# A change to a kernel

A Trainium2 kernel in raw Bass. Each change is traced through the code before it is run; then its result is given, and at the end why.

## The inputs

From the reference program:

~~~python
D_MODEL = 1024
BATCH = 1
SEQ = 256
DEPTH = 2
CHUNK = 64
N_A_LAYERS = DEPTH // 2
N_B_LAYERS = DEPTH - N_A_LAYERS
MIX_WIDTH = D_MODEL
MEM_TOKENS = 256
MEM_HEADS = 4
MEM_WIDTH = D_MODEL // 4
MEM_HEAD_DIM = MEM_WIDTH // MEM_HEADS
A_WIDTH = MIX_WIDTH - MEM_WIDTH
A_HEADS = 4
A_HEAD_DIM = A_WIDTH // A_HEADS
A_CONV = 4
B_HEAD_DIM = 64
B_HEADS = A_WIDTH // B_HEAD_DIM
B_WIDTH = B_HEADS * B_HEAD_DIM
BAND_CHUNKS = 9
BAND = BAND_CHUNKS * CHUNK
KV_PAD = BAND - CHUNK
MAX_REL = 128
REL_SIZE = MAX_REL + CHUNK
D_FF = ((8 * D_MODEL // 3 + 127) // 128) * 128
FFN_CONV = 3
A_IN = 4 * A_WIDTH + 2 * A_HEADS + MEM_WIDTH
B_IN = B_WIDTH + MEM_WIDTH
EPS = 1e-6
D_FF_2 = 2816
N_NORMS = 6
HEAD_DIM = 64
CONV_CH = 512
CONV_K = 31
SWA_HQ = 8
SWA_HKV = 2
SWA_G = SWA_HQ // SWA_HKV
WINDOW = 128
BLK = 128
FOX_H = 16
AB_IN = 2 * CONV_CH + SWA_HQ * HEAD_DIM + 2 * SWA_HKV * HEAD_DIM
AB_OUT = CONV_CH + SWA_HQ * HEAD_DIM
FOX_IN = 3 * FOX_H * HEAD_DIM + FOX_H
NEG = -1e30
def setup_inputs(seed=0):
    out = dict(first_inputs(seed))
    for name, value in second_inputs(seed + 1).items():
        if name != "x":
            out[name + "_2"] = value
    return out
def setup_inputs(seed=0):
    import zlib
    import numpy as np
    out = dict(_drawn_inputs(seed))
    spreads = {}
    factors = {'a_conv_b': 5.126, 'ffn_conv_b': 3.146, 'conv_ln_b_2': 3.628}
    for name, (base, spread) in spreads.items():
        noise = np.random.default_rng([zlib.crc32(name.encode()), seed]).standard_normal(out[name].shape)
        drawn = base * np.exp(spread * noise) if base else spread * noise
        out[name] = __import__('jax').numpy.asarray(drawn.astype(out[name].dtype))
    for name, factor in factors.items():
        out[name] = (out[name] * factor).astype(out[name].dtype)
    return out
~~~

## The kernel

This version passes the check below. Parts that the changes do not touch are left out, as marked.

~~~python
from contextlib import ExitStack
import concourse.bass as bass
from concourse import mybir
F32 = mybir.dt.float32
F32R = mybir.dt.float32r
BF16 = mybir.dt.bfloat16
ALU = mybir.AluOpType
ACT = mybir.ActivationFunctionType
AXX = mybir.AxisListType.X
P = 128
D = 1024
NCH = D // P
SEQ = 256
NTB = SEQ // P
HALF = 512
RING = 10
# ... lines 17 to 22 left out
FCH = DFF // P
A_WIDTH = 768
A_HEADS = 4
A_DH = A_WIDTH // A_HEADS
ACH = A_WIDTH // P
VA = A_DH + 1
DH = 64
# ... lines 30 to 34 left out
CONV_K = 31
# ... lines 36 to 38 left out
XW = 4 * (QUADS - 1) + SEQ
# ... lines 40 to 43 left out
CAUSAL = 3 * P
# ... lines 45 to 76 left out
ORDER = ["M0", "M1", "GQ", "VO0", "VO1", "VO2"] + [("ffn", 0)] + \
        ["VA", "VB"] + [("ffn", 1)] + [("ffn", 2)] + ["ABQ", "ABK", "GU0", "GU1"] + [("ffn", 3)] + [("ffn", 4)] + \
        ["FV0", "FVB", "FVA"] + [("ffn", 5)]
GI = {name: n for n, name in enumerate(ORDER)}
TI = {name: n for n, name in enumerate(g for g in ORDER if g not in
                                       ("VO0", "VO1", "VO2", "VA", "VB", "GU0", "GU1", "FVB", "FVA", "FV0"))}
OUT = {"a": (34, [6, 7, 0, 1, 2, 3, 4, 5], 2), "band": (128, [6, 7, 0, 1, 2, 3, 4, 5], 4),
       "swa": (282, [4, 5, 6, 7, 0, 1, 2, 3], 4), "fox": (446, [0, 1, 2, 3, 4, 5, 6, 7], 4)}
EVENTS = ["a", 0, "band", 1, 2, "swa", 3, 4, "fox", 5]
EV = {name: n for n, name in enumerate(EVENTS)}
POST = 4
FINAL = EV[1]
FREED = {}
# ... lines 90 to 123 left out
C_MIX, C_FFN, C_KV, C_FINAL, C_ACW, C_ACB, C_AHG = 0, 16, 32, 40, 48, 96, 108
C_NG2, C_LNG, C_LNB = 128, 224, 228
C_FCW = [256, 384]
C_FCB = [256 + 66, 384 + 66]
C_CW, C_CB = 512, 636
NORMS = {"a": (1, 1, 0, C_MIX), 0: (2, 2, 1, C_FFN), "kv": (3, 3, 2, C_KV), "band": (3, 4, 2, C_MIX + 8), "kv2": (3, 5, 2, C_KV),
# ... lines 130 to 155 left out
def build(nc, x, mem, norm_mix_g, norm_ffn_g, a_w_in, a_gate_b, a_conv_w, a_conv_b, a_head_g, a_w_out,
# ... lines 157 to 161 left out
    with ctx:
        def sb(name, shape, dt=F32):
            return ctx.enter_context(nc.sbuf_tensor(name, shape, dt))
        def sem(name):
            return ctx.enter_context(nc.semaphore(name))
        w_hi = sb("w_hi", [P, RING, SLOTE], F32R)
        with nc.sbuf_tensor("raw", [P, RING, SLOTE], F32) as raw:
# ... lines 169 to 172 left out
        with nc.sbuf_tensor("tk", [P, NTB, HALF], F32) as tk:
            pass
        hid_even = sb("hid_even", [P, 2, 2, SEQ], F32R)
        with nc.sbuf_tensor("stack_b", [P, 2 * HALF], F32) as stack_b:
# ... lines 177 to 179 left out
        with nc.sbuf_tensor("post_g", [P, D], F32) as post_g:
# ... lines 181 to 190 left out
        ident = sb("ident", [P, P])
# ... lines 192 to 210 left out
        emm = sb("emm", [P, NTB, A_HEADS])
        small = sb("small", [P, 2, 12])
        tap_w = sb("tap_w", [P, CCH, 4, QUADS])
        fold = sb("fold", [P, GRP])
# ... lines 215 to 220 stand in the diff
        with nc.sbuf_tensor("rowf", [P, CAUSAL], F32R) as rowf:
            pass
        misc = sb("misc", [P, 4 * CAUSAL])
        with nc.sbuf_tensor("aux", [P, B_HEADS * CAUSAL], F32) as aux:
# ... lines 225 to 232 left out
        e_sb = [aux[:, 3072:3072 + CAUSAL], aux[:, 3072 + CAUSAL:3840],
                tk[:, 0, 0:CAUSAL], tk[:, 1, 0:CAUSAL]]
# ... lines 235 to 276 left out
        conv_gate = [cv[:, 2 + b, :] for b in range(NTB)]
# ... lines 278 to 281 left out
        def act_part(part, c, b):
            return act_parts[:, part, c, b * P:(b + 1) * P]
# ... lines 284 to 303 left out
        def slot_size(t):
            return 4 * NARROW if t in NARROW_SLOTS else 2 * HALF
        two = [ctx.enter_context(nc.psum_tensor(f"two{j}", [P, 1024], F32)) for j in range(4)]
        bank = [two[j // 2][:, j % 2 * 512:(j % 2 + 1) * 512] for j in range(8)]
# ... lines 308 to 314 left out
        pj, tb, st = bank[4:6], bank[6:8], bank[3]
        num_at = [bank[6], bank[2], bank[6], bank[7]]
        def hm_turned(b, c):
            return (tb if c >= 3 else pj)[b][:, c % 3 * P:(c % 3 + 1) * P]
        place, before = {}, {}
        for phase, ways in WAYS.items():
            for n, way in enumerate(ways):
                earlier = [k for k in range(n) if ways[k] == way]
# ... lines 323 to 328 stand in the diff
        w_dn = sem("w_dn")
        pj_full = [sem(f"pj_full{b}") for b in range(NTB)]
        pj_free = [sem(f"pj_free{b}") for b in range(NTB)]
        t_full = [sem(f"t_full{b}") for b in range(NTB)]
# ... lines 333 to 335 left out
        ah = sem("ah")
        al = sem("al")
# ... lines 338 to 434 left out
        cv_var = sem("cv_var")
        cv_std = sem("cv_std")
        cv_z = sem("cv_z")
        cv_silu = sem("cv_silu")
# ... lines 439 to 444 stand in the diff
        stored = sem("stored")
        block = ctx.enter_context(nc.Block())
        def cols(c0, c=0, n=1):
            return par[:, c0 + c:c0 + c + n]
        @block.sync
        def _(sp):
            def slot_free(t):
                if t < RING:
                    return
                kind, n = FREED[t - RING]
                sp.wait_ge({"tm": w_tm, "pj": pj_full[1], "gu": gu_full, "fp": fp_full, "dn": w_dn, "acc": acc_full}[kind], n)
# ... lines 456 to 469 left out
            def ffn(f, w_gate, g0, w_up, u0, w_down, between=None):
                gv, uv = by_rows(w_gate), by_rows(w_up)
                for i in range(4):
                    t = FFN_AT[f] + i
                    slot_free(t)
                    dst = raw[:, t % RING, 0:2 * HALF].rearrange("p (k n) -> p k n", k=2)
                    sp.dma_start(dst[:, :, 0:FW], gv[:, 2 * i:2 * i + 2, g0:g0 + FW]).then_inc(landed[t % RING], 16)
                    sp.dma_start(dst[:, :, FW:2 * FW], uv[:, 2 * i:2 * i + 2, u0:u0 + FW]).then_inc(landed[t % RING], 16)
# ... lines 478 to 493 left out
            for half in range(2):
                sp.dma_start(mem_tok[:, 0, half * HALF:(half + 1) * HALF],
                             mem[0, 0:P, half * HALF:(half + 1) * HALF]).then_inc(mem_in[half], 16)
# ... lines 497 to 525 left out
            def load_relb(h):
                sp.wait_ge(acc_full, 4 * EV["a"] + 4)
# ... lines 528 to 546 left out
            for j in range(2):
                for i in range(4):
                    t = GROUPS[f"GU{j}"][0] + i
                    slot_free(t)
                    dst = raw[:, t % RING, 0:2 * HALF].rearrange("p (k n) -> p k n", k=2)
# ... lines 552 to 571 left out
            for b in range(NTB):
                for half in range(2):
                    sp.wait_ge(x_upd, 4 * EV[5] + 2 * b + half + 1)
                    sp.dma_start(out[0, b * P:(b + 1) * P, half * HALF:(half + 1) * HALF],
                                 x_tok[:, b, half * HALF:(half + 1) * HALF]).then_inc(stored, 16)
            sp.wait_ge(stored, 16 * 4)
        @block.gpsimd
        def _(pool):
            nc.gpsimd.memset(eps[:, 0:1], EPS)
            nc.gpsimd.memset(eps[:, 1:2], 4 * EPS)
            nc.gpsimd.memset(ident[:, :], 0.0).then_inc(ident_ready, 1)
# ... lines 583 to 638 left out
            pool.wait_ge(acc_full, 4 * EV["band"] + 4)
# ... lines 640 to 680 left out
            pool.wait_ge(w_dn, FREED[OUT["swa"][0] + 1][1])
# ... lines 682 to 686 left out
        def _(act):
            split = [0]
            def splits(upto):
                while split[0] <= min(upto, SLOTS - 1):
                    t = split[0]
                    act.wait_ge(landed[t % RING], LANDED[t])
                    n = slot_size(t)
                    nc.scalar.copy(w_hi[:, t % RING, 0:n], raw[:, t % RING, 0:n]).then_inc(hi_done, 1)
                    split[0] += 1
            def fetch_table(function):
                nc.scalar.activation(fetch[:, :], eps[:, 0:1], function)
            def moment_x(ni, b):
# ... lines 699 to 706 left out
                nc.scalar.activation(ssx[:, b:b + 1], ssx[:, b:b + 1], ACT.Sqrt, bias=eps[:, 0:1], scale=1.0 / D).then_inc(std_x, 1)
            def moment_h0(e, b):
                p, scale = e - POST, (1.0 if EVENTS[e] in OUT else 4.0) / D
                bias = eps[:, 0:1] if EVENTS[e] in OUT else eps[:, 1:2]
                act.wait_ge(acc_full, 4 * e + 2 * b + 1)
                gain = 1.0 if EVENTS[e] in OUT else rx[:, b:b + 1]
                nc.scalar.activation(junk[:, 0:HALF], acc[b][0], ACT.Square, scale=gain, accum_out=ssh[:, b, 0:1]).then_inc(sq_h, 1)
                act.wait_ge(sq_h, 4 * p + 2 * b + 1)
                nc.scalar.activation(msh[:, b:b + 1], ssh[:, b, 0:1], ACT.Identity, bias=bias, scale=scale).then_inc(sum_h, 1)
            def moment_h1(e, b):
                p, scale = e - POST, (1.0 if EVENTS[e] in OUT else 4.0) / D
                gain = 1.0 if EVENTS[e] in OUT else rx[:, b:b + 1]
                act.wait_ge(acc_full, 4 * e + 2 * b + 2)
                nc.scalar.activation(junk[:, HALF:D], acc[b][1], ACT.Square, scale=gain, accum_out=ssh[:, b, 1:2]).then_inc(sq_h, 1)
                act.wait_ge(sq_h, 4 * p + 2 * b + 2)
                act.wait_ge(sum_h, 2 * p + b + 1)
                nc.scalar.activation(msh[:, b:b + 1], ssh[:, b, 1:2], ACT.Sqrt, bias=msh[:, b:b + 1], scale=scale).then_inc(std_h, 1)
            def normed_hi(key, b, between=None):
                idx, inst, ni, col = NORMS[key]
                alone = b == 0 and ahead(idx)
                for c in range(NCH):
# ... lines 728 to 733 left out
                    nc.scalar.activation(act_part(0, c, b), x_turned(idx, b, c), ACT.Copy, scale=cols(col, c)).then_inc(ah, 1)
            def arrive(e, key, table, tail=True):
                first = OUT[EVENTS[e]][0] + NCH if EVENTS[e] in OUT else FFN_AT[EVENTS[e]] + 6 * STEPS
                ni = NORMS[key][2]
                fetch_table(ACT.Sqrt)
                def second_block():
                    if e >= POST:
                        moment_h1(e, 1)
                    if e == FINAL:
                        moment_x(N_FINAL, 1)
                if e >= POST:
                    moment_h0(e, 0)
                    moment_h1(e, 0)
                    moment_h0(e, 1)
                if e == FINAL:
                    moment_x(N_FINAL, 0)
                normed_hi(key, 0, second_block)
                splits(first + 3)
                moment_x(ni, 0)
                normed_hi(key, 1)
                if not tail:
                    return
                moment_x(ni, 1)
                splits(first + 5)
                if table:
                    fetch_table(table)
            def rx_ready(key, b):
                act.wait_ge(rx_done, 2 * NORMS[key][2] + b + 1)
            def whole(name, b):
                act.wait_ge(pj_full[b], GI[name] + 1)
            def ffn(f, conv):
                first = FFN_AT[f]
                def silu(b):
                    whole(("ffn", f), b)
                    rx_ready(f, b)
                    nc.scalar.activation(gate_t[b], pj[b][:, 0:FW], ACT.Silu, scale=rx[:, b:b + 1]).then_inc(ff_ga[b], 1)
# ... lines 770 to 772 left out
                def take(b):
# ... lines 774 to 776 left out
                    nc.scalar.copy(gu_t[b][:, FW:2 * FW], pj[b][:, FW:2 * FW]).then_inc(pj_free[b], 1)
# ... lines 778 to 799 left out
                for s in range(1, STEPS):
# ... lines 801 to 806 left out
                    if conv:
                        if n > 1:
                            act.wait_ge(ff_act, n - 1)
                        for k in range(2):
                            c = 2 * s + k
                            ins = nc.scalar.activation(gate_cv_all[:, k, :], gate_all[:, k, :], ACT.Identity,
                                                       bias=cols(C_FCB[f], c), scale=cols(C_FCW[f] + 2 * FCH, c))
# ... lines 814 to 825 left out
                    if s == LAST:
                        act.wait_ge(w_dn, FREED[down_slots(f, LAST - 2) + 1][1])
# ... lines 828 to 835 left out
            def turned(name, dst, b, n):
                act.wait_ge(t_full[b], TI[name] + 1)
                nc.scalar.copy(dst, tb[b][:, 0:n * P].rearrange("p (k t) -> p k t", k=n)).then_inc(t_free[b], 1)
            def exps(phase, n):
                kind, h, _ = PAIRS[phase][n]
                g = PAIR0[phase] + n
                sm = small[:, g % 2, :]
                act.wait_ge(h_max, g + 1)
                if g >= 2:
                    act.wait_ge(h_pt, g - 1)
                for half in range(2):
                    src = place[g][:, half * 512:] if kind.startswith("mem") else \
                        (s_band if kind == "band" else s_sb)[:, g % 2, half * CAUSAL:]
                    for b, (lo, hi) in enumerate(cuts(kind)):
                        c = 2 * half + b
                        ins = nc.scalar.activation(p_sb[:, g % 2, half * 512 + lo:half * 512 + hi], src[:, lo:hi], ACT.Exp,
                                                   bias=sm[:, c:c + 1], scale=DH ** -0.5, accum_out=sm[:, 4 + c:5 + c])
                if kind == "swa":
                    ins = nc.scalar.activation(sm[:, 8:12], sm[:, 8:12], ACT.Exp)
                ins.then_inc(h_exp, 1)
            def pt_copy(phase, n):
                kind, _, _ = PAIRS[phase][n]
                g, w = PAIR0[phase] + n, width(kind)
                act.wait_ge(h_pt, g + 1)
                if g >= 2:
                    act.wait_ge(h_o, g - 1)
                nc.scalar.copy(pt_sb[:, g % 2, :].rearrange("p (a n) -> p a n", a=2)[:, :, 0:w],
                               place[g][:, :].rearrange("p (a n) -> p a n", a=2)[:, :, 0:w]).then_inc(h_ptc, 1)
            def o_hi(phase, n):
                g, (kind, _, c) = PAIR0[phase] + n, PAIRS[phase][n]
                act.wait_ge(h_o, g + 1)
                nc.scalar.copy(out_whole(kind, c, 0), place[g][:, 0:SEQ]).then_inc(h_ohi, 1)
# ... lines 868 to 878 left out
            def log_sigmoid(n, k):
                act.wait_ge(gates_z, n)
                nc.scalar.activation(lf_sb[:, :, 0:k], za_sb[:, :, 0:k], ACT.Exp, scale=-1.0).then_inc(gates_e, 1)
                act.wait_ge(gates_e, 2 * n - 1)
                nc.scalar.activation(za_sb[:, :, 0:k], lf_sb[:, :, 0:k], ACT.Ln, bias=1.0).then_inc(gates_e, 1)
            act.wait_ge(ident_ready, 1)
            fetch_table(ACT.Sqrt)
            def mem_hi(b, half):
                act.wait_ge(xt_full, 2 * b + half + 1)
                nc.scalar.copy(act_parts[:, 0, 4 * half:4 * half + 4, b * P:(b + 1) * P],
                               acc[b][half].rearrange("p (k t) -> p k t", k=4)).then_inc(ah, 4)
# ... lines 890 to 911 left out
            def take_vo(j, b):
                name = f"VO{j}"
                whole(name, b)
                if j == 0:
                    nc.scalar.activation(vaug[:, b, 0:2, 0:A_DH], pj[b][:, 0:2 * A_DH].rearrange("p (h e) -> p h e", h=2), ACT.Copy,
                                         scale=rx[:, b:b + 1])
# ... lines 918 to 924 left out
                ins.then_inc(pj_free[b], 1)
            def last_tap(name):
                act.wait_ge(fp_taken, PI[name] + 1)
                for m in range(2):
                    c = a_chunk(name) + m
                    ins = nc.scalar.activation(qk[:, c, :], raw_qk[:, m, :], ACT.Identity, bias=cols(C_ACB, c),
                                               scale=cols(C_ACW + 3 * 12, c))
# ... lines 932 to 936 left out
            def exp_decay(h):
                act.wait_ge(ml_x, h + 1)
                nc.scalar.activation(e_sb[h], p_sb[:, h % 2, 0:CAUSAL], ACT.Exp).then_inc(ml_e, 1)
# ... lines 940 to 956 left out
            nc.scalar.activation(emm[:, :, :], emm[:, :, :], ACT.Exp, scale=-1.0).then_inc(gates_em, 1)
# ... lines 958 to 986 left out
            for b in range(NTB):
                act.wait_ge(pj_free[b], GI["VO1"] + 1)
            nc.scalar.activation(o_gate[:, :, 0:SEQ], o_gate[:, :, 0:SEQ], ACT.Sigmoid).then_inc(gate_open, 1)
# ... lines 990 to 993 left out
            def head_squares(stage):
# ... lines 995 to 1003 left out
                nc.scalar.activation(small[:, 1, 4 * stage:4 * stage + 4], small[:, 0, 4 * stage:4 * stage + 4], ACT.Sqrt,
                                     bias=eps[:, 0:1], scale=1.0 / A_DH).then_inc(ml_std, 1)
            def heads_hi(stage):
                for b in range(NTB):
                    act.wait_ge(ml_t, 2 * stage + b + 1)
                    for c in range(3 * stage, 3 * stage + 3):
                        nc.scalar.activation(act_part(0, c, b), hm_turned(b, c), ACT.Copy, scale=cols(C_AHG, c)).then_inc(ml_yhi, 1)
# ... lines 1011 to 1016 left out
            arrive(EV["a"], 0, ACT.Silu)
            ffn(0, True)
            arrive(EV[0], "kv", None, tail=False)
            def take_v(name, b, at, n):
                whole(name, b)
                rx_ready("kv", b)
                to_values(b, at, 0, n).then_inc(pj_free[b], 1)
            def hi_chunk(key, c, b):
                nc.scalar.activation(act_part(0, c, b), acc[b][c // 4][:, c % 4 * P:(c % 4 + 1) * P], ACT.Copy,
                                     scale=cols(NORMS[key][3], c)).then_inc(ah, 1)
            def band_hi(b):
                if b == 0:
                    whole("VA", 0)
# ... lines 1030 to 1037 stand in the diff
                for b in range(NTB):
# ... lines 1039 to 1046 stand in the diff
            take_v("VA", 1, 0, HALF)
            splits(119)
            exps("band", 0)
            splits(122)
            pt_copy("band", 0)
            splits(123)
            o_hi("band", 0)
# ... lines 1054 to 1057 left out
            exps("band", 1)
            splits(128)
            pt_copy("band", 1)
            splits(130)
            o_hi("band", 1)
            exps("band", 2)
            splits(131)
            exps("band", 3)
            splits(132)
            pt_copy("band", 2)
            exps("band", 4)
# ... lines 1069 to 1076 left out
            take_v("VB", 1, HALF, SEQ)
            o_hi("band", 4)
            exps("band", 5)
            splits(136)
            exps("band", 6)
            pt_copy("band", 5)
            splits(137)
            o_hi("band", 5)
            pt_copy("band", 6)
            exps("band", 7)
            splits(139)
            o_hi("band", 6)
            pt_copy("band", 7)
            splits(140)
            o_hi("band", 7)
            splits(141)
            arrive(EV["band"], 1, ACT.Silu)
# ... lines 1094 to 1105 stand in the diff
            def take_turned_u(c):
                act.wait_ge(u_full, c)
                nc.scalar.copy(cv[:, c, :], bank[2][:, 0:SEQ]).then_inc(u_taken[c], 1)
            def take_key(b):
                to_tkq("ABK", "swa", b, P)
                to_values(b, 0, P, P).then_inc(pj_free[b], 1)
            def conv_out(c):
                act.wait_ge(cv_pe, c + 1)
                nc.scalar.activation(cv[:, c, :], bank[4 + c][:, 0:SEQ], ACT.Identity, bias=cols(C_CB, c)).then_inc(cv_pe_out, 1)
            to_tkq("ABQ", "swa", 0).then_inc(pj_free[0], 1)
            splits(275)
            to_tkq("ABQ", "swa", 1).then_inc(pj_free[1], 1)
            splits(277)
            take_key(0)
            splits(278)
            take_key(1)
            splits(279)
# ... lines 1123 to 1148 stand in the diff
            o_hi("swa", 2)
            pt_copy("swa", 3)
            splits(289)
            o_hi("swa", 3)
            fetch_table(ACT.Sqrt)
# ... lines 1154 to 1160 left out
            nc.scalar.activation(rstd_c, bank[5][:, 0:SEQ], ACT.Sqrt, bias=eps[:, 0:1]).then_inc(cv_std, 1)
            for c in range(CCH):
                act.wait_ge(cv_z, c + 1)
                nc.scalar.activation(sqv[:, c, :], cv[:, c, :], ACT.Silu, bias=cols(C_LNB, c),
                                     scale=cols(C_LNG, c)).then_inc(cv_silu, 1)
# ... lines 1166 to 1168 left out
            arrive(EV["swa"], 3, ACT.Silu)
            ffn(3, False)
            arrive(EV[3], 4, ACT.Silu)
            ffn(4, False)
            arrive(EV[4], "fox", ACT.Exp)
            def take_values(name, at, b, n):
# ... lines 1175 to 1183 stand in the diff
            take_values("FVA", SEQ * 2, 0, NARROW)
            splits(432)
            take_values("FVA", SEQ * 2, 1, NARROW)
            splits(435)
# ... lines 1188 to 1204 stand in the diff
            for b in range(NTB):
                moment_h0(EV[5], b)
                moment_h1(EV[5], b)
        @block.vector
        def _(dve):
# ... lines 1210 to 1215 left out
            def splits(upto):
                while split[0] <= min(upto, SLOTS - 1):
                    t = split[0]
                    dve.wait_ge(hi_done, t + 1)
                    r, n = t % RING, slot_size(t)
                    nc.vector.tensor_tensor(w_lo[:, r, 0:n], raw[:, r, 0:n], w_hi[:, r, 0:n], ALU.subtract).then_inc(lo_done, 1)
                    split[0] += 1
            def root_x(ni, b):
                dve.wait_ge(std_x, 2 * ni + b + 1)
                nc.vector.reciprocal(rx[:, b:b + 1], ssx[:, b:b + 1]).then_inc(rx_done, 1)
            def rx_ready(key, b):
                dve.wait_ge(rx_done, 2 * NORMS[key][2] + b + 1)
            def normed_lo(key, b, halves=(0, 1)):
                idx, inst, ni, col = NORMS[key]
                for half in halves:
                    dve.wait_ge(ah, 16 * inst + 8 * b + 4 * half + 4)
# ... lines 1232 to 1272 left out
            def arrive(e, key, tail=True):
                first = OUT[EVENTS[e]][0] + NCH if EVENTS[e] in OUT else FFN_AT[EVENTS[e]] + 6 * STEPS
                ni = NORMS[key][2]
                residual(e, 0)
                if e == FINAL:
                    final_norm(0)
                if e < POST:
                    residual(e, 1)
                else:
                    gained(e, 1, 0)
                normed_lo(key, 0, [0])
                if e == FINAL:
                    final_norm(1)
                if e >= POST:
                    gained(e, 1, 1)
                    added(e, 1)
                normed_lo(key, 0, [1])
                splits(first + 3)
                root_x(ni, 0)
                normed_lo(key, 1)
                if not tail:
                    return
                root_x(ni, 1)
                splits(first + 5)
            def ffn(f, conv):
                first = FFN_AT[f]
                def gated(b):
                    dve.wait_ge(ff_ga[b], f + 1)
                    nc.vector.tensor_tensor(hid_t[b], pj[b][:, FW:2 * FW], gate_t[b], ALU.mult).then_inc(pj_free[b], 1)
# ... lines 1302 to 1322 left out
                def halves_sum(part, f, s, dst):
                    dve.wait_ge(ff_half[part], wide(f, s))
                    nc.vector.tensor_tensor(dst, wide_half(part, 0), half_sb[part], ALU.add).then_inc(ff_sum[part], 1)
# ... lines 1326 to 1379 left out
            def scores(phase, n):
# ... lines 1381 to 1388 left out
                else:
# ... lines 1390 to 1394 left out
                    for half in range(2):
                        bias = swab[:, n % 2, half * CAUSAL:(half + 1) * CAUSAL] if kind == "swa" else causal[:, :]
# ... lines 1397 to 1412 left out
            def probs(phase, n):
                kind, _, _ = PAIRS[phase][n]
                g = PAIR0[phase] + n
                sm = small[:, g % 2, :]
                dve.wait_ge(h_exp, g + 1)
                if kind == "swa":
                    step(nc.vector.tensor_tensor(sm[:, 4:8], sm[:, 4:8], sm[:, 8:12], ALU.add))
                step(nc.vector.reciprocal(sm[:, 4:8], sm[:, 4:8]))
                for half in range(2):
                    for b, (lo, hi) in enumerate(cuts(kind)):
                        p = p_sb[:, g % 2, half * 512 + lo:half * 512 + hi]
                        ins = nc.vector.tensor_scalar(p, p, sm[:, 4 + 2 * half + b:5 + 2 * half + b], None, ALU.mult)
                ins.then_inc(h_p, 1)
# ... lines 1426 to 1440 left out
            def gate_logits(name, key, b, lo, n, bias):
                dve.wait_ge(pj_full[b], GI[name] + 1)
# ... lines 1443 to 1445 left out
            def sigmoid_start(name, k, zcol):
                for b in range(NTB):
                    dve.wait_ge(pj_free[b], GI[name] + 1)
# ... lines 1449 to 1455 left out
            def take_mem(j, b):
                dve.wait_ge(pj_full[b], GI[f"M{j}"] + 1)
                nc.vector.tensor_copy(tk[:, b, 0:SEQ], pj[b][:, 0:SEQ])
                nc.vector.tensor_copy(mv[:, j, b, :], pj[b][:, SEQ:HALF]).then_inc(pj_free[b], 1)
            def mem_lo(b, half):
                dve.wait_ge(ah, 8 * b + 4 * half + 4)
# ... lines 1462 to 1494 left out
            def take_gq(b):
                gate_logits("GQ", "a", b, 0, GATES, gate_b[:, :])
                nc.vector.tensor_scalar(tk[:, b, 0:SEQ], pj[b][:, GATES:NARROW], rx[:, b:b + 1], None, ALU.mult).then_inc(pj_free[b], 1)
# ... lines 1498 to 1568 left out
            def heads_lo(stage):
                for b in range(NTB):
                    dve.wait_ge(ml_yhi, 6 * stage + 3 * b + 3)
                    for c in range(3 * stage, 3 * stage + 3):
                        nc.vector.scalar_tensor_tensor(out=act_part(1, c, b), in0=hm_turned(b, c), scalar=cols(C_AHG, c),
                                                       in1=act_part(0, c, b), op0=ALU.mult, op1=ALU.subtract).then_inc(ml_ylo, 1)
# ... lines 1575 to 1644 left out
            for b in range(NTB):
                dve.wait_ge(pj_free[b], GI["VO2"] + 1)
# ... lines 1647 to 1652 left out
            arrive(EV["a"], 0)
            ffn(0, True)
            arrive(EV[0], "kv", tail=False)
            def lo_chunk(key, c, b):
                nc.vector.scalar_tensor_tensor(out=act_part(1, c, b), in0=acc[b][c // 4][:, c % 4 * P:(c % 4 + 1) * P],
                                               scalar=cols(NORMS[key][3], c), in1=act_part(0, c, b), op0=ALU.mult,
                                               op1=ALU.subtract).then_inc(al, 1)
            def band_lo(b, halves=(0, 1)):
# ... lines 1661 to 1666 stand in the diff
                    dve.wait_ge(ah, 16 * NORMS["kv2"][1] + 8 * half + 4 * b + 4)
                    for c in range(4 * half, 4 * half + 4):
                        lo_chunk("kv2", c, b)
            def take_part(name, src, dst):
                dve.wait_ge(fp_full, PI[name] + 1)
                nc.vector.tensor_tensor(dst, src.rearrange("p (k t) -> p k t", k=2), rstd2, ALU.mult).then_inc(fp_taken, 1)
# ... lines 1673 to 1677 left out
            root_x(NORMS["kv"][2], 1)
            splits(115)
            dve.wait_ge(rstd_ps, SPREAD.index("kv") + 1)
# ... lines 1681 to 1718 left out
            probs("band", 5)
            scores("band", 6)
            splits(136)
            probs("band", 6)
# ... lines 1723 to 1725 left out
            probs("band", 7)
# ... lines 1727 to 1729 left out
            splits(141)
            arrive(EV["band"], 1)
            ffn(1, True)
            arrive(EV[1], 2)
            ffn(2, False)
# ... lines 1735 to 1743 stand in the diff
            def take_turned_u(c):
                dve.wait_ge(u_full, c)
                nc.vector.tensor_copy(cv[:, c, :], bank[3][:, 0:SEQ]).then_inc(u_taken[c], 1)
            splits(275)
            turned("ABQ", qk[:, 0:4, :], 0, 0, 4).then_inc(t_free[0], 1)
            splits(277)
            turned("ABQ", qk[:, 0:4, :], 1, 0, 4).then_inc(t_free[1], 1)
            splits(278)
            for b in range(NTB):
# ... lines 1753 to 1785 stand in the diff
            for c in range(CCH):
                nc.vector.tensor_tensor(cv[:, c, :], cv[:, c, :], bank[4][:, 0:SEQ], ALU.subtract).then_inc(cv_c, 1)
            dve.wait_ge(cv_std, 1)
            step(nc.vector.reciprocal(rstd_c, rstd_c))
# ... lines 1790 to 1795 left out
            arrive(EV["swa"], 3)
            ffn(3, False)
            arrive(EV[3], 4)
            ffn(4, False)
            arrive(EV[4], "fox")
            def take_fvb(b):
                gate_logits("FVB", "fox", b, NARROW - FOX_H, FOX_H, fox_b[:, :])
                nc.vector.tensor_scalar(vtok[:, b, D - NARROW + FOX_H:D], pj[b][:, 0:NARROW - FOX_H], rx[:, b:b + 1], None,
                                        ALU.mult).then_inc(pj_free[b], 1)
# ... lines 1805 to 1842 left out
            for m in range(4):
# ... lines 1844 to 1849 left out
                    o_lo("fox", 2 * m - 1)
                if m < 3:
                    take_pair(m + 1, 0)
                probs("fox", 2 * m)
# ... lines 1854 to 1865 stand in the diff
                residual(EV[5], b)
        @block.tensor
        def _(pe):
            def mm(dst, a, w, start, stop):
                return nc.tensor.matmul(dst, a, w, start=start, stop=stop, skip_group_check=True)
# ... lines 1871 to 1875 left out
            def project(name, b, between=None):
                a, ns, n = GROUPS[name]
                per = NCH // ns
                if GI[name]:
                    pe.wait_ge(pj_free[b], GI[name])
                for k in range(NCH):
                    t = a + k // per
# ... lines 1883 to 1885 left out
                    if k % per == 0:
                        slot_ready(t)
                    hi, lo = whole_slot(t, per)
                    mm(pj[b][:, 0:n], act_part(0, k, b), hi[:, k % per, :], k == 0, False)
                    mm(pj[b][:, 0:n], act_part(0, k, b), lo[:, k % per, :], False, False)
                    ins = mm(pj[b][:, 0:n], act_part(1, k, b), hi[:, k % per, :], False, k == NCH - 1)
# ... lines 1892 to 1898 stand in the diff
                    pe.wait_ge(pj_free[b], GI[name])
                for k in range(NCH):
                    if k % per == 0:
                        slot_ready(a + k // per)
# ... lines 1903 to 1909 stand in the diff
                    hi, lo = whole_slot(a + k // per, per)
                    pe.wait_ge(al, 16 * inst + 8 * b + k + 1)
                    ins = mm(pj[b][:, 0:n], act_part(1, k, b), hi[:, k % per, :], False, k == NCH - 1)
                    if b and k % per == per - 1 and k < NCH - 1:
                        ins.then_inc(w_tm, 1)
                ins.then_inc(pj_full[b], 1)
            def turn(name, b, n, src=None):
                pe.wait_ge(pj_free[b], GI[name] + 1)
                if TI[name]:
                    pe.wait_ge(t_free[b], TI[name])
                src = tk[:, b, :] if src is None else src
                for c in range(n):
                    ins = nc.tensor.transpose(tb[b][:, c * P:(c + 1) * P], src[:, c * P:(c + 1) * P], ident[:, :])
                ins.then_inc(t_full[b], 1)
            def turn_x(key, b):
                idx = NORMS[key][0]
                for half in range(2):
                    if idx == 1:
                        pe.wait_ge(x_in[b], 16)
                    elif idx - 2 == FINAL:
# ... lines 1930 to 1932 left out
                    for c in range(4 * half, 4 * half + 4):
                        ins = nc.tensor.transpose(x_turned(idx, b, c), x_tok[:, b, c * P:(c + 1) * P], ident[:, :])
                        if c == 0 and b == 0 and ahead(idx):
                            ins.then_inc(xt_full, 1)
                    ins.then_inc(xt_full, 1)
# ... lines 1938 to 1945 stand in the diff
                slot_ready(t)
                hi, lo = whole_slot(t, 4)
                for k in range(4):
                    c = 4 * i + k
                    if normed:
                        pe.wait_ge(ah, normed(c))
                        pe.wait_ge(al, normed(c))
                    for j in range(2):
                        d, w = dst[:, j * SEQ:(j + 1) * SEQ], slice(j * P, (j + 1) * P)
                        mm(d, hi[:, k, w], act_parts[:, 0, c, :], c == 0 and j == 0, False)
                        mm(d, hi[:, k, w], act_parts[:, 1, c, :], False, False)
                        ins = mm(d, lo[:, k, w], act_parts[:, 0, c, :], False, c == NCH - 1)
                ins.then_inc(fp_full if i else w_tm, 1)
            def ffn(f, conv):
                def turn_hid(b):
                    turn(("ffn", f), b, 4 if conv else 2, gu_t[b] if conv else hid_t[b])
                def gate_or_up(s, part):
# ... lines 1963 to 1971 left out
                    else:
                        pe.wait_ge(pj_free[part], GI[("ffn", f)] + 1)
                    for i in range(2):
                        t = gate_slots(f, s) + 2 * part + i
                        slot_ready(t)
                        hi, lo = whole_slot(t, 4)
# ... lines 1978 to 1989 left out
                        ins.then_inc(gu_full if i else w_tm, 1)
                def down(s, b, halves=(0, 1)):
# ... lines 1992 to 1997 left out
                    for half in halves:
                        for k in range(2):
                            t = down_slots(f, s) + k
                            slot_ready(t)
                            hi, lo = whole_slot(t, 2)
# ... lines 2003 to 2033 left out
            def out_chunk(phase, ready, i, b, halves=(0, 1), last=1):
# ... lines 2035 to 2038 left out
                hi, lo = whole_slot(t, 2)
# ... lines 2040 to 2070 left out
            def scores(phase, n):
# ... lines 2072 to 2075 left out
                dst = [place[g][:, half * 512:(half + 1) * 512] for half in range(2)]
# ... lines 2077 to 2127 left out
            def all_taken(name, last_turn):
                for b in range(NTB):
                    pe.wait_ge(pj_free[b], GI[name] + 1)
# ... lines 2131 to 2138 left out
            def first_slot(b, i):
                a, ns, n = GROUPS["M0"]
                per = NCH // ns
                hi, lo = whole_slot(a + i, per)
# ... lines 2143 to 2152 left out
                if i == ns - 1:
                    ins.then_inc(pj_full[b], 1)
                elif b:
                    ins.then_inc(w_tm, 1)
# ... lines 2157 to 2209 left out
            def numerator(h):
# ... lines 2211 to 2217 left out
                dst = num_at[h]
                nc.tensor.matmul(dst[:, 0:VA], pt_sb[:, h % 2, 0:P], vaug[:, 0, h, :], start=True, stop=True, skip_group_check=True)
                nc.tensor.matmul(dst[:, VA:2 * VA], pt_sb[:, h % 2, P:2 * P], vaug[:, 0, h, :], start=True, stop=False, skip_group_check=True)
                nc.tensor.matmul(dst[:, VA:2 * VA], pt_sb[:, h % 2, 2 * P:3 * P], vaug[:, 1, h, :], start=False, stop=True,
                                 skip_group_check=True).then_inc(ml_num, 1)
            def turn_heads(stage):
                for b in range(NTB):
                    if stage:
                        pe.wait_ge(ml_h, 3 + b)
                    else:
                        pe.wait_ge(pj_free[b], GI["VO2"] + 1)
# ... lines 2229 to 2258 left out
            pe.wait_ge(pj_free[0], GI["VO0"] + 1)
# ... lines 2260 to 2265 left out
            pe.wait_ge(pj_free[1], GI["VO0"] + 1)
# ... lines 2267 to 2314 left out
            def band_normed(c):
                return 16 * NORMS["band"][1] + NCH + c + 1
            def keys_normed(c):
                return 16 * NORMS["kv2"][1] + 8 * (c // 4) + 4 + c % 4 + 1
            def band_part(name, dst, i):
                if i == 0 and name in ("Q2", "K0", "K1", "K2"):
                    pe.wait_ge(fp_taken, PI[name] - 1)
                part(name, dst, i, {"QM": band_normed, "K0": keys_normed}.get(name))
            def band_ready(c, b):
                pe.wait_ge(h_olo, PAIR0["band"] + (c - 6 if c >= 6 else c + 2) + 1)
            def band_out(i, b):
                if i == 0:
                    pe.wait_ge(h_olo, PAIR0["band"] + (6 if b else 3))
# ... lines 2328 to 2334 stand in the diff
            pe.wait_ge(pj_free[0], GI["VA"] + 1)
            band_part("Q0", bank[4], 0)
            pe.wait_ge(fp_taken, PI["QM"] + 1)
            scores("band", 0)
            band_part("Q0", bank[4], 1)
            pe.wait_ge(pj_free[1], GI["VA"] + 1)
# ... lines 2341 to 2372 left out
            for b in range(NTB):
                pe.wait_ge(pj_free[b], GI["VB"] + 1)
# ... lines 2375 to 2399 left out
            def stack(i):
                for b in range(NTB):
                    pe.wait_ge(pj_free[b], GI["GU0"] + 1)
                for g in range(2):
# ... lines 2404 to 2407 left out
                    for b in range(NTB):
                        for r in range(4):
                            lo, hi = (0, CONV_K + P - r) if b == 0 else (CONV_K + P - r, XW)
# ... lines 2411 to 2415 left out
            def turn_u(c):
                for b in range(NTB):
                    pe.wait_ge(pj_free[b], GI[f"GU{c // 2}"] + 1)
# ... lines 2419 to 2423 left out
            def conv(c, q0=0, q1=QUADS):
# ... lines 2425 to 2430 left out
                if c < 2:
                    pe.wait_ge(pj_free[c], GI["GU1"] + 1)
                else:
                    pe.wait_ge(h_olo, PAIR0["swa"] + 3)
                for q in range(q0, q1):
                    for g in range(4):
                        ins = nc.tensor.matmul(bank[4 + c][GRP * g:GRP * g + GRP, 0:SEQ], tap_cols(c, g)[:, GRP * q:GRP * q + GRP],
                                               stacked(c, g)[:, 4 * q:4 * q + SEQ], start=q == 0, stop=q == QUADS - 1,
                                               skip_group_check=True)
# ... lines 2440 to 2515 left out
            def fox_part(m, which, i):
# ... lines 2517 to 2519 left out
                if i == 0 and m == 0:
                    pe.wait_ge(pj_free[which], GI["FVA"] + 1)
# ... lines 2522 to 2599 left out
~~~

## The check

Each version is built for the chip and then run in the instruction-level simulator with its race detector on. The run must end, and the outputs must be finite and agree with the reference within bounds. A version can fail by a data race, a semaphore race, a deadlock, NaN or inf, wrong values, a read of memory that it has not written, or a refusal by the build. The simulator fills memory that was never written with NaN and refuses most reads of bytes that still belong to an earlier tile.

## Change 1, to the kernel above

~~~diff
--- before.py
+++ after.py
@@ -215,6 +215,7 @@
         shift = sb("shift", [P, CONV_K + P])
         ssx = sb("ssx", [P, NTB])
         rx = sb("rx", [P, NTB])
+        half_rx = sb("half_rx", [P, NTB])
         ssh = sb("ssh", [P, NTB, 2])
         msh = sb("msh", [P, NTB])
         rs = sb("rs", [P, NTB])
@@ -323,6 +324,7 @@
                 place[PAIR0[phase] + n] = two[way]
                 before[PAIR0[phase] + n] = PAIR0[phase] + earlier[-1] + 1 if earlier else 0
         landed = [sem(f"landed{r}") for r in range(RING)]
+        va_rounded = sem("va_rounded")
         hi_done = sem("hi_done")
         lo_done = sem("lo_done")
         w_tm = sem("w_tm")
@@ -439,6 +441,8 @@
         cv_hi = sem("cv_hi")
         cv_lo = sem("cv_lo")
         swab_ready = sem("swab_ready")
+        rx_halved = sem("rx_halved")
+        cv_tanh = sem("cv_tanh")
         cv_gate = [sem(f"cv_gate{b}") for b in range(NTB)]
         cv_pe = sem("cv_pe")
         cv_pe_out = sem("cv_pe_out")
@@ -1030,8 +1034,8 @@
                 for c in range(NCH):
                     if b and c % 4 == 0:
                         act.wait_ge(al, 16 * NORMS["kv"][1] + 8 * b + c + 4)
-                    if b and c % 2 == 0:
-                        act.wait_ge(w_tm, FREED[108 + c // 2][1]) if c < 6 else whole("VA", 1)
+                    if b and c == 0:
+                        act.wait_ge(va_rounded, 1)
                     hi_chunk("band", c, b)
             def keys_hi(half):
                 act.wait_ge(fp_full, PI["Q2"] + 1) if half else act.wait_ge(w_tm, FREED[PART_AT["Q2"]][1])
@@ -1039,8 +1043,9 @@
                     for c in range(4 * half, 4 * half + 4):
                         hi_chunk("kv2", c, b)
             band_hi(0)
+            splits(112)
+            band_hi(1)
             splits(113)
-            band_hi(1)
             moment_x(NORMS["kv"][2], 1)
             take_v("VA", 0, 0, HALF)
             splits(114)
@@ -1094,12 +1099,19 @@
             ffn(1, True)
             arrive(EV[1], 2, ACT.Silu)
             ffn(2, False)
-            arrive(EV[2], "swa", ACT.Sigmoid)
+            arrive(EV[2], "swa", ACT.Exp)
+            for b in range(NTB):
+                rx_ready("swa", b)
+            nc.scalar.mul(half_rx[:, :], rx[:, :], 0.5).then_inc(rx_halved, 1)
+            act.wait_ge(rx_halved, 1)
             def take_gate(j, b):
                 whole(f"GU{j}", b)
-                rx_ready("swa", b)
-                nc.scalar.activation(conv_gate[b], pj[b][:, 0:SEQ], ACT.Sigmoid,
-                                     scale=rx[:, b:b + 1]).then_inc(cv_gate[b], 1)
+                if j:
+                    act.wait_ge(pj_free[b], GI["GU0"] + 1)
+                h = half_rx[:, b:b + 1]
+                nc.scalar.activation(conv_gate[b], pj[b][:, 0:SEQ], ACT.Tanh, scale=h).then_inc(cv_tanh, 1)
+                act.wait_ge(cv_tanh, 2 * j + b + 1)
+                nc.scalar.activation(conv_gate[b], conv_gate[b], ACT.Identity, bias=h, scale=h).then_inc(cv_gate[b], 1)
             def copy_stacked(c, i):
                 act.wait_ge(x_full, 4 * c + 2 * i + 1)
                 nc.scalar.copy(stacked(c, 2 * i), bank[2][:, 0:XW]).then_inc(x_act, 1)
@@ -1123,26 +1135,25 @@
             take_gate(0, 0)
             splits(280)
             exps("swa", 0)
+            exps("swa", 1)
             splits(281)
-            exps("swa", 1)
             take_gate(0, 1)
             pt_copy("swa", 0)
             splits(282)
             pt_copy("swa", 1)
             o_hi("swa", 0)
             copy_stacked(0, 0)
-            splits(284)
+            splits(283)
             take_gate(1, 0)
             o_hi("swa", 1)
+            exps("swa", 2)
             copy_stacked(0, 1)
             splits(285)
-            exps("swa", 2)
+            take_gate(1, 1)
+            exps("swa", 3)
+            take_turned_u(2)
+            pt_copy("swa", 2)
             splits(286)
-            exps("swa", 3)
-            take_gate(1, 1)
-            splits(287)
-            pt_copy("swa", 2)
-            take_turned_u(2)
             conv_out(0)
             splits(288)
             conv_out(1)
@@ -1175,9 +1186,8 @@
                 whole(name, b)
                 rx_ready("fox", b)
                 to_values(b, at, 0, n).then_inc(pj_free[b], 1)
+            take_values("FV0", 0, 0, HALF)
             splits(428)
-            take_values("FV0", 0, 0, HALF)
-            splits(429)
             take_values("FV0", 0, 1, HALF)
             splits(431)
             log_sigmoid(2, FOX_H)
@@ -1188,17 +1198,20 @@
             for m in range(4):
                 t = fox_slots(m, 0)
                 splits(t + 8)
+                if m == 3:
+                    o_hi("fox", 5)
                 exps("fox", 2 * m)
-                if m:
+                if m in (1, 2):
                     o_hi("fox", 2 * m - 1)
                 splits(t + 9)
                 exps("fox", 2 * m + 1)
                 pt_copy("fox", 2 * m)
-                splits(t + 10)
+                splits(t + (11 if m == 3 else 10))
                 pt_copy("fox", 2 * m + 1)
                 o_hi("fox", 2 * m)
+            splits(455)
             o_hi("fox", 7)
-            splits(459)
+            splits(457)
             arrive(EV["fox"], 5, ACT.Silu)
             ffn(5, False)
             fetch_table(ACT.Sqrt)
@@ -1661,6 +1674,10 @@
                 for c in [4 * half + i for half in halves for i in range(4)]:
                     if c % 4 == 0:
                         dve.wait_ge(ah, 16 * NORMS["band"][1] + 8 * b + c + 4)
+                    if b and c < 6 and c % 2 == 0:
+                        dve.wait_ge(w_tm, FREED[108 + c // 2][1])
+                    elif b and c == 6:
+                        dve.wait_ge(pj_full[1], GI["VA"] + 1)
                     lo_chunk("band", c, b)
             def keys_lo(half):
                 for b in range(NTB):
@@ -1735,9 +1752,8 @@
             arrive(EV[2], "swa")
             def take_u(j, b):
                 dve.wait_ge(cv_gate[b], j + 1)
-                nc.vector.scalar_tensor_tensor(out=tk[:, b, j * SEQ:(j + 1) * SEQ], in0=pj[b][:, SEQ:HALF], scalar=rx[:, b:b + 1],
-                                               in1=conv_gate[b], op0=ALU.mult,
-                                               op1=ALU.mult).then_inc(pj_free[b], 1)
+                nc.vector.tensor_tensor(tk[:, b, j * SEQ:(j + 1) * SEQ], pj[b][:, SEQ:HALF], conv_gate[b],
+                                        ALU.mult).then_inc(pj_free[b], 1)
             def copy_stacked(c, i):
                 dve.wait_ge(x_full, 4 * c + 2 * i + 2)
                 nc.vector.tensor_copy(stacked(c, 2 * i + 1), bank[3][:, 0:XW]).then_inc(x_dve, 1)
@@ -1753,33 +1769,30 @@
                 turned("ABK", qk[:, 4:5, :], b, 0, 1).then_inc(t_free[b], 1)
             splits(279)
             take_u(0, 0)
-            splits(280)
             scores("swa", 0)
             scores("swa", 1)
+            probs("swa", 0)
+            splits(280)
+            probs("swa", 1)
             splits(281)
-            probs("swa", 0)
             take_u(0, 1)
-            probs("swa", 1)
             splits(282)
             take_turned_u(1)
             o_lo("swa", 0)
             copy_stacked(0, 0)
-            splits(284)
-            take_u(1, 0)
             scores("swa", 2)
             o_lo("swa", 1)
+            take_u(1, 0)
             copy_stacked(0, 1)
-            splits(285)
+            splits(284)
             scores("swa", 3)
             probs("swa", 2)
-            splits(286)
+            splits(285)
             take_u(1, 1)
+            take_turned_u(3)
             probs("swa", 3)
-            splits(287)
-            take_turned_u(3)
             splits(288)
             o_lo("swa", 2)
-            splits(289)
             o_lo("swa", 3)
             splits(291)
             dve.wait_ge(cv_mu, 1)
@@ -1854,12 +1867,13 @@
                 scores("fox", 2 * m + 1)
                 splits(t + 9)
                 probs("fox", 2 * m + 1)
-                splits(t + 10)
+                splits(t + (11 if m == 3 else 10))
                 if m < 3:
                     take_pair(m + 1, 1)
             o_lo("fox", 6)
+            splits(454)
             o_lo("fox", 7)
-            splits(459)
+            splits(457)
             arrive(EV["fox"], 5)
             ffn(5, False)
             for b in range(NTB):
@@ -1892,7 +1906,7 @@
                     if b and k % per == per - 1 and k < NCH - 1:
                         ins.then_inc(w_tm, 1)
                 ins.then_inc(pj_full[b], 1)
-            def first_project(name, b, key, mid=None):
+            def first_project(name, b, key, mid=None, rounded_read=None):
                 a, ns, n = GROUPS[name]
                 per, inst = NCH // ns, NORMS[key][1]
                 if GI[name]:
@@ -1903,7 +1917,9 @@
                     hi, lo = whole_slot(a + k // per, per)
                     pe.wait_ge(ah, 16 * inst + 8 * b + k + 1)
                     mm(pj[b][:, 0:n], act_part(0, k, b), hi[:, k % per, :], k == 0, False)
-                    mm(pj[b][:, 0:n], act_part(0, k, b), lo[:, k % per, :], False, False)
+                    ins = mm(pj[b][:, 0:n], act_part(0, k, b), lo[:, k % per, :], False, False)
+                if rounded_read:
+                    ins.then_inc(rounded_read, 1)
                 if mid:
                     mid()
                 for k in range(NCH):
@@ -1938,8 +1954,7 @@
             def spread_rstd(key, dst):
                 for b in range(NTB):
                     pe.wait_ge(rx_done, 2 * NORMS[key][2] + b + 1)
-                    ins = nc.tensor.matmul(dst[:, b * P:(b + 1) * P], rx[:, b:b + 1].to_broadcast([P, P]), ident[:, :],
-                                           start=True, stop=True, skip_group_check=True)
+                    ins = nc.tensor.transpose(dst[:, b * P:(b + 1) * P], rx[:, b:b + 1].to_broadcast([P, P]), ident[:, :])
                 ins.then_inc(rstd_ps, 1)
             def part(name, dst, i, normed=None):
                 t = PART_AT[name] + i
@@ -2328,7 +2343,7 @@
                 out_chunk("band", band_ready, i, b)
             turn_x("kv", 0)
             first_project("VA", 0, "kv", lambda: turn_x("kv", 1))
-            first_project("VA", 1, "kv")
+            first_project("VA", 1, "kv", rounded_read=va_rounded)
             band_part("QM", bank[7], 0)
             band_part("QM", bank[7], 1)
             spread_rstd("kv", bank[6])
~~~

### Trace

1. Hunks in order.
 - `half_rx` [P,2] F32 is allocated, 8 bytes per partition.
 - Semaphores `va_rounded`, `rx_halved` and `cv_tanh` are added.
 - ACT `band_hi(1)`: the `w_tm`/`pj_full` waits become one `va_rounded` wait; `splits(112)` goes before it, `splits(113)` after.
 - ACT swa: table Exp, `half_rx`, and a gate made of Tanh then Identity in `cv[:, 2+b]`. The ACT order is shuffled.
 - ACT fox: `FV0` split counts, `o_hi("fox",5)` earlier, splits 453/455/457.
 - DVE `band_lo`: new `w_tm`/`pj_full` waits. `take_u` becomes `tensor_tensor`. The swa order is shuffled. Fox splits are 453/454/457.
 - PE: `first_project` gains `rounded_read`; `spread_rstd` uses transpose.

2. Is `act_part(0,c,1)` still being read when `band_hi(1)` overwrites it? PE reads part 0 in the first loop of `first_project("VA",1)`. `ins` after k=7 is the last such matmul and increments `va_rounded` to 1. The second loop reads `act_part(1,k,b)` only. The Trainium skill (tensor engine) says matmuls end in program order, so the value 1 covers k=0..7. The other reader is DVE `normed_lo("kv",1)`. ACT keeps `al >= 16*inst+8+c+4` at c=0 and c=4, which covers chunks 0-3 and then 4-7. Both readers are closed.

3. What protects `act_part(1,c,1)`, which used to be guarded through ACT? `band_lo(1)` now waits itself. c=0 waits `FREED[108]`, c=2 waits `FREED[109]`, c=4 waits `FREED[110]`, and c=6 waits `pj_full[1] >= GI["VA"]+1`. PE increments `w_tm` at k=1,3,5, after the lo reads of 0-1, 2-3 and 4-5, and `pj_full` after k=7. Each pair of chunks is covered. For b=0, the `ah` wait follows ACT's `whole("VA",0)`.

4. Can those waits cycle? `VA` b=1 needs `al` of kv, which `normed_lo` gives inside `arrive`, and slots 108-111. With `first`=108, `splits(first+3)` reaches 111 on both engines before. ACT's 113 follows `band_hi(1)`, which needs nothing from `band_lo(1)`. Even if DVE asks for `hi_done` 114 before `band_lo(1)`, no loop forms.

5. PSUM: ACT reads `acc[1][0]` while DVE may be in `acc[1][1]`, then moves on only after `al` for the second half. `band_lo(1)` half 0 starts after ACT's fourth chunk, when ACT has moved to `acc[1][1]`. If `acc[b][half]` are separate banks, nothing meets; its definition is left out, but the passing order had the same half-by-half handover.

6. `spread_rstd`: the matmul gave sum over k of rx[k]*ident[k,j] = rx[j]. The transpose is `in.T @ identity`, the same rx[j] in every row. Input, identity and PSUM are all F32, and the step-0 operand was already a PE operand. An fp32 transpose into an F32 bank is what `turn` does too, and nothing accumulates here. Legal and equal.

7. Gate algebra: t = tanh(g*rx/2), then t*rx/2 + rx/2 = rx*sigmoid(g*rx). `take_u` multiplies raw u by it, so rx enters u once, as before. `half_rx` is written after `rx_ready("swa", b)` for both b and waited through `rx_halved`. DVE `root_x(ni,1)` waits on nothing that follows the mul. `tensor_tensor` has one PSUM input and one SBUF input. Tanh shares exp's set by the Trainium skill's ScalarE page.

8. `cv_tanh`: the calls run (0,0), (0,1), (1,0), (1,1), waiting 1, 2, 3, 4. All increments are ACT's own and each is waited at once. The rewrite of `conv_gate[b]` at j=1 waits `pj_free[b] >= GI["GU0"]+1`, hence after `take_u(0,b)`. `take_turned_u(2)` writes `cv[:,2]`; `turn_u(2)` waits both `pj_free` of GU1, so `take_u(1,0)` is finished. `take_turned_u(3)` writes `cv[:,3]`; `turn_u(3)` waits both `pj_free` of GU1 too, so `take_u(1,1)` is finished.

9. Swa order, first part. DVE: `take_u(0,0)`, scores 0 and 1, probs 0, splits 280, probs 1, 281, `take_u(0,1)`. ACT: gate(0,0), 280, exps 0, exps 1, 281, gate(0,1). probs 1 needs exps 1, which needs scores 1, already given. `take_u(0,1)` now waits on probs 1, but probs 1 needs only PE's scores 1, which also preceded `take_u(0,1)` before. No cycle. `scores(2)` rewrites buffer 0 after DVE has passed `h_exp` of both pairs.

10. Middle part. DVE: scores 2, o_lo 1, `take_u(1,0)`, copy, 284. ACT: 283, gate(1,0), o_hi 1, exps 2, copy, 285, gate(1,1). o_lo 1 needs o_hi 1, which needs gate(1,0) and so GU1 b=0 on slots 278-281, split by both at 281. DVE's 284 needs ACT's 285, whose predecessors need scores 2 only. The question left is whether PE puts something waiting on `take_u(1,0)` before scores 2; the PE order (2440-2515) is left out.

11. Late part. ACT does `take_turned_u(2)` before `pt_copy(2)`, and DVE does `take_turned_u(3)` before probs 3. This hangs only if PE issues the value product of pair 2 before `turn_u(2)`, or the turn of pair 3 before `turn_u(3)`. The printed PE lines do not show that order. Gate(1,1) ahead of exps 3 is harmless: formerly `take_u(1,1)` preceded probs 3, so PE's GU1 b=1 cannot depend on probs 3.

12. Swa splits: out slots are 282-289. DVE reaches 285 before `take_u(1,1)`, 288 before o_lo 2 and 291 after o_lo 3. Dropping 289 only delays the last chunk's slot behind o_lo 3, which waits on o_hi 3, and ACT has 289 before that.

13. Fox start: FV0 has slots 422-425, and `arrive` splits to 427. Taking b=0 before 428 and b=1 after 428 starves nothing.

14. `o_hi("fox",5)` before exps 6: could PE's product 5 need probs 6? DVE does `o_lo("fox", 2*m-1)` ahead of `probs("fox", 2*m)`, and o_lo 5 needs o_hi 5, so the passing order already rules that out. `pt_copy(5)` is at m=2. o_hi 1, 3, 5, 7 each occur once.

15. Fox splits: m=3 has t=442 and 453. Slots up to 455 replace up to 445, the fox parts of m=3, freed before scores 6 and 7. DVE's 454 before o_lo 7 needs `hi_done` 455, which ACT gives before o_hi 7. 457 needs out slots 446-447 freed, with o_lo 7 already done on DVE. `arrive` has `first`=454 and itself asks for 457 and 459, so the rest follows.

16. Weighing: no race or value fault is found in the printed lines. The riskiest new access is ACT's earlier overwrite of `act_part(0,c,1)`, closed by `ins.then_inc(rounded_read, 1)` with the kept `al` wait. The residual risk is a hang from step 11 in the unseen PE order. The forecast is a pass.

Verdict before the run: it passes the check (chance of passing: 80 in 100).

### Result

The version passed the check. It also gave the right result on a Trainium2 chip.

## Why change 1 passed

A near version failed with a data race:

~~~text
PsumBankConflict: PSUM bank conflict (core 0): DVE READ(two1) and the earlier Activation READ(two1) both use PSUM bank 2, partitions 0-31, and nothing orders them: the earlier instruction is Activation instruction #339 and engine DVE is only synchronized with Activation instructions through #338.
Prior Instruction I-1907 : ACT Activation out=[dt.float32r@act_parts_set+384:[[4096, 128], [1, 128]]] in=[dt.float32@two1_set+128:[[1024, 128], [1, 128]], 0, dt.float32@par_set+9:[[640, 128], [1, 1]], 0] func=ActivationFunctionType.Copy  update:S[ah]++1
[cut]
~~~

From that version to this one (the hunks that bear on the fault; 6 others are left out):

~~~diff
--- before.py
+++ after.py
@@ -1671,8 +1673,10 @@
             def band_lo(b, halves=(0, 1)):
                 for c in [4 * half + i for half in halves for i in range(4)]:
-                    if b:
-                        dve.wait_ge(ah, 16 * NORMS["band"][1] + 8 + c + 1)
-                    elif c % 4 == 0:
-                        dve.wait_ge(ah, 16 * NORMS["band"][1] + c + 4)
+                    if c % 4 == 0:
+                        dve.wait_ge(ah, 16 * NORMS["band"][1] + 8 * b + c + 4)
+                    if b and c < 6 and c % 2 == 0:
+                        dve.wait_ge(w_tm, FREED[108 + c // 2][1])
+                    elif b and c == 6:
+                        dve.wait_ge(pj_full[1], GI["VA"] + 1)
                     lo_chunk("band", c, b)
             def keys_lo(half):
~~~

The easiest break is two engines reading one PSUM bank in block 1's band normalisation. ACT's `hi_chunk("band", c, 1)` and DVE's `lo_chunk("band", c, 1)` both read `acc[1][c // 4]`, four chunks per bank.

This version keeps `dve.wait_ge(ah, 16 * NORMS["band"][1] + 8 * b + c + 4)` at c=0 and c=4. DVE therefore enters a half only after ACT has read all four of its chunks. By then ACT is in the other half, or finished.

The near version waited `+ 8 + c + 1` before each chunk. Its message names I-1907, which reads `two1_set+128` with `par_set+9` and writes `act_parts_set+384`: chunk 1 of block 1. DVE was synchronised only through #338, likely chunk 0, so its read, likely `lo_chunk` c=0, could meet #339 in bank 2. The PSUM page states that reads against reads collide in one bank and quadrant.

The new DVE waits on `w_tm` and `pj_full[1]` protect something else. They hold each write of `act_part(1, c, 1)` until PE has read that pair of chunks, an order that DVE formerly got through ACT's waits.

The trace in hindsight. The forecast was right. Step 5 decided it: `band_lo(1)` half 0 starts after ACT's fourth chunk, exactly the order that the near version lost. Step 16 ranked the overwrite of `act_part(0,c,1)` above it, and step 2 closes that one correctly. Step 10 is false in "whose predecessors need scores 2 only": before `splits(285)` ACT also waits on `h_o` in `o_hi("swa", 1)`, on `pj_full[0]` in `take_gate(1, 0)` and on `x_full` in `copy_stacked(0, 1)`. Steps 10 and 11 left the PE order open; the pass shows no hang there. Steps 4, 10, 13 and 15 inferred slot numbers from left-out tables, and step 5 lacked the definition of `acc`; the message places the block 1 read in `two1`, bank 2.

To carry over. When two engines read the same PSUM bank in turn, check that the second engine's wait counts the first engine's last read of that bank; a per-chunk wait that protects the data still lets the reads collide.
